# Dense feed-forward computed directly in transposed form, with hidden-state handshakes renumbered, and the expert overflow count moved in the vector queue

A Trainium2 kernel in raw Bass, reviewed for correctness before it was run.

## The reference

~~~python
import math
import jax, jax.numpy as jnp
from jax import lax
import numpy as np
D_MODEL = 1024
BATCH = 1
SEQ = 256
DEPTH = 2
PLE_DIM = 256
N_MIXERS = 2
N_EVEN = (DEPTH + 1) // 2
N_ODD = DEPTH // 2
DH = 64
N_HEADS = D_MODEL // (2 * DH)
QK_WIDTH = N_HEADS * 2 * DH
V_WIDTH = N_HEADS * 2 * DH
QKV_WIDTH = 2 * QK_WIDTH + V_WIDTH
ATTN_SCALE = 1.0 / math.sqrt(DH)
ROPE_THETA = 10000.0
Q_BLOCK = 128
POOL_WINDOWS = (2, 4, 8, 16)
N_GROUPS = len(POOL_WINDOWS)
GROUP_W = D_MODEL // N_GROUPS
D_FF = 2816
N_EXPERTS = 8
TOP_K = 2
D_FF_EXPERT = 3584
RMS_EPS = 1e-6
kernel_name = "hybrid_diffattn_pool_moe_ple"
def rms_norm(x, g, eps=RMS_EPS):
    xf = x.astype(jnp.float32)
    y = xf * lax.rsqrt(jnp.mean(xf * xf, axis=-1, keepdims=True) + eps)
    return (y * g.astype(jnp.float32)).astype(x.dtype)
def rope_tables(seq, dim):
    inv = 1.0 / (ROPE_THETA ** (jnp.arange(0, dim, 2, dtype=jnp.float32) / dim))
    ang = jnp.arange(seq, dtype=jnp.float32)[:, None] * inv[None, :]
    return jnp.cos(ang), jnp.sin(ang)
def apply_rope(x, cos, sin):
    c = cos[None, :, None, None, :].astype(x.dtype)
    s = sin[None, :, None, None, :].astype(x.dtype)
    x1, x2 = jnp.split(x, 2, axis=-1)
    return jnp.concatenate([x1 * c - x2 * s, x2 * c + x1 * s], axis=-1)
def diff_attention(xn, w_qkv, w_o, q_norm, k_norm, lq1, lk1, lq2, lk2, subln_g, lam_init):
    B, S, _ = xn.shape
    qkv = xn @ w_qkv
    q, k, v = jnp.split(qkv, [QK_WIDTH, 2 * QK_WIDTH], axis=-1)
    q = q.reshape(B, S, N_HEADS, 2, DH)
    k = k.reshape(B, S, N_HEADS, 2, DH)
    v = v.reshape(B, S, N_HEADS, 2 * DH)
    cos, sin = rope_tables(S, DH)
    q = apply_rope(rms_norm(q, q_norm), cos, sin)
    k = apply_rope(rms_norm(k, k_norm), cos, sin)
    lam = (jnp.exp(jnp.sum(lq1.astype(jnp.float32) * lk1.astype(jnp.float32)))
           - jnp.exp(jnp.sum(lq2.astype(jnp.float32) * lk2.astype(jnp.float32)))
           + lam_init)
    outs = []
    for blk in range(S // Q_BLOCK):
        q0 = blk * Q_BLOCK
        q1 = q0 + Q_BLOCK
        qb = q[:, q0:q1]
        kb = k[:, :q1]
        vb = v[:, :q1]
        s = jnp.einsum('bqhcd,bkhcd->bhcqk', qb, kb).astype(jnp.float32) * ATTN_SCALE
        mask = jnp.arange(q1)[None, :] <= jnp.arange(q0, q1)[:, None]
        s = jnp.where(mask, s, -jnp.inf)
        a = jax.nn.softmax(s, axis=-1)
        a = a[:, :, 0] - lam * a[:, :, 1]
        outs.append(jnp.einsum('bhqk,bkhe->bqhe', a.astype(vb.dtype), vb))
    o = jnp.concatenate(outs, axis=1)
    o = rms_norm(o, subln_g) * (1.0 - lam_init)
    return o.reshape(B, S, V_WIDTH) @ w_o
def pool_mixer(xn, w_pool, b_pool, scale):
    B, S, D = xn.shape
    xg = xn.reshape(B, S, N_GROUPS, GROUP_W).astype(jnp.float32)
    csum = jnp.cumsum(xg, axis=1)
    t = jnp.arange(S)
    outs = []
    for g, w in enumerate(POOL_WINDOWS):
        cg = csum[:, :, g]
        prev = jnp.pad(cg, ((0, 0), (w, 0), (0, 0)))[:, :S]
        cnt = jnp.minimum(t + 1, w).astype(jnp.float32)[None, :, None]
        outs.append((cg - prev) / cnt - xg[:, :, g])
    y = jnp.stack(outs, axis=2).astype(xn.dtype)
    y = jnp.einsum('bsgc,gce->bsge', y, w_pool) + b_pool
    return y.reshape(B, S, D) * scale
def swiglu(xn, w_gate, w_up, w_down):
    return (jax.nn.silu(xn @ w_gate) * (xn @ w_up)) @ w_down
def moe_swiglu(xn, w_router, w_gate, w_up, w_down):
    logits = (xn @ w_router).astype(jnp.float32)
    top_v, top_i = lax.top_k(logits, TOP_K)
    top_w = jax.nn.softmax(top_v, axis=-1)
    gates = jnp.sum(jax.nn.one_hot(top_i, N_EXPERTS, dtype=jnp.float32) * top_w[..., None], axis=-2)
    out = jnp.zeros_like(xn)
    for e in range(N_EXPERTS):
        ye = swiglu(xn, w_gate[e], w_up[e], w_down[e])
        out = out + gates[..., e:e + 1].astype(xn.dtype) * ye
    return out
def setup_inputs(seed: int = 0) -> dict:
    key = jax.random.key(seed)
    ks = iter(jax.random.split(key, 40))
    f32 = jnp.float32
    def w(shape, fan_in):
        return jax.random.normal(next(ks), shape, f32) * (fan_in ** -0.5)
    def gain(shape):
        return 1.0 + 0.02 * jax.random.normal(next(ks), shape, f32)
    return {
        "x": jax.random.normal(next(ks), (BATCH, SEQ, D_MODEL), f32),
        "p": jax.random.normal(next(ks), (DEPTH, BATCH, SEQ, PLE_DIM), f32),
        "norm_mix": gain((DEPTH, D_MODEL)),
        "norm_ffn": gain((DEPTH, D_MODEL)),
        "norm_ple": gain((DEPTH, D_MODEL)),
        "attn_w_qkv": w((N_EVEN, D_MODEL, QKV_WIDTH), D_MODEL),
        "attn_w_o": w((N_EVEN, V_WIDTH, D_MODEL), V_WIDTH),
        "attn_q_norm": gain((N_EVEN, DH)),
        "attn_k_norm": gain((N_EVEN, DH)),
        "attn_lambda_q1": 0.1 * jax.random.normal(next(ks), (N_EVEN, DH), f32),
        "attn_lambda_k1": 0.1 * jax.random.normal(next(ks), (N_EVEN, DH), f32),
        "attn_lambda_q2": 0.1 * jax.random.normal(next(ks), (N_EVEN, DH), f32),
        "attn_lambda_k2": 0.1 * jax.random.normal(next(ks), (N_EVEN, DH), f32),
        "attn_subln": gain((N_EVEN, 2 * DH)),
        "pool_w": w((N_ODD, N_GROUPS, GROUP_W, GROUP_W), GROUP_W),
        "pool_b": 0.02 * jax.random.normal(next(ks), (N_ODD, N_GROUPS, GROUP_W), f32),
        "pool_scale": 1.0 + 0.1 * jax.random.normal(next(ks), (N_ODD, D_MODEL), f32),
        "ffn_w_gate": w((N_EVEN, D_MODEL, D_FF), D_MODEL),
        "ffn_w_up": w((N_EVEN, D_MODEL, D_FF), D_MODEL),
        "ffn_w_down": w((N_EVEN, D_FF, D_MODEL), D_FF),
        "moe_router": w((N_ODD, D_MODEL, N_EXPERTS), D_MODEL),
        "moe_w_gate": w((N_ODD, N_EXPERTS, D_MODEL, D_FF_EXPERT), D_MODEL),
        "moe_w_up": w((N_ODD, N_EXPERTS, D_MODEL, D_FF_EXPERT), D_MODEL),
        "moe_w_down": w((N_ODD, N_EXPERTS, D_FF_EXPERT, D_MODEL), D_FF_EXPERT),
        "ple_w_proj": w((DEPTH, PLE_DIM, D_MODEL), PLE_DIM),
        "ple_w_gate": w((DEPTH, D_MODEL, D_MODEL), D_MODEL),
    }
def reference(x, p, norm_mix, norm_ffn, norm_ple,
              attn_w_qkv, attn_w_o, attn_q_norm, attn_k_norm,
              attn_lambda_q1, attn_lambda_k1, attn_lambda_q2, attn_lambda_k2, attn_subln,
              pool_w, pool_b, pool_scale,
              ffn_w_gate, ffn_w_up, ffn_w_down,
              moe_router, moe_w_gate, moe_w_up, moe_w_down,
              ple_w_proj, ple_w_gate):
    h = x
    for i in range(DEPTH):
        j = i // 2
        xn = rms_norm(h, norm_mix[i])
        if i % N_MIXERS == 0:
            lam_init = 0.8 - 0.6 * math.exp(-0.3 * i)
            mix = diff_attention(xn, attn_w_qkv[j], attn_w_o[j], attn_q_norm[j], attn_k_norm[j],
                                 attn_lambda_q1[j], attn_lambda_k1[j],
                                 attn_lambda_q2[j], attn_lambda_k2[j], attn_subln[j], lam_init)
        else:
            mix = pool_mixer(xn, pool_w[j], pool_b[j], pool_scale[j])
        h = h + mix
        xn = rms_norm(h, norm_ffn[i])
        if i % 2 == 0:
            ff = swiglu(xn, ffn_w_gate[j], ffn_w_up[j], ffn_w_down[j])
        else:
            ff = moe_swiglu(xn, moe_router[j], moe_w_gate[j], moe_w_up[j], moe_w_down[j])
        h = h + ff
        gate = jax.nn.sigmoid(rms_norm(h, norm_ple[i]) @ ple_w_gate[i])
        h = h + gate * (p[i].astype(h.dtype) @ ple_w_proj[i])
    return h
_drawn_inputs = setup_inputs
def setup_inputs(seed=0):
    import zlib
    import numpy as np
    out = dict(_drawn_inputs(seed))
    spreads = {}
    factors = {'norm_ple': 200.0,
     'attn_q_norm': 2.793,
     'attn_lambda_q1': 2.957,
     'attn_lambda_k1': 6.682,
     'attn_subln': 3.013,
     'pool_b': 19.354,
     'norm_ffn': 3.566,
     'attn_lambda_k2': 3.128,
     'pool_scale': 3.483}
    for name, (base, spread) in spreads.items():
        noise = np.random.default_rng([zlib.crc32(name.encode()), seed]).standard_normal(out[name].shape)
        drawn = base * np.exp(spread * noise) if base else spread * noise
        out[name] = __import__('jax').numpy.asarray(drawn.astype(out[name].dtype))
    for name, factor in factors.items():
        out[name] = (out[name] * factor).astype(out[name].dtype)
    return out
~~~

## The kernel before

This version passed the check below.

Parts that the change does not touch are left out, as marked.

~~~python
from contextlib import ExitStack
import concourse.bass as bass
from concourse import mybir
F32 = mybir.dt.float32
BF16 = mybir.dt.bfloat16
F32R = mybir.dt.float32r
I32 = mybir.dt.int32
U32 = mybir.dt.uint32
ALU = mybir.AluOpType
ACT = mybir.ActivationFunctionType
AX_X = mybir.AxisListType.X
P = 128
SEQ = 256
TT = SEQ // P
D = 1024
KD = D // P
DH = 64
HEADS = D // (2 * DH)
SUB = 2 * HEADS
NE = 8
FF = 2816
FE = 3584
PLE = 256
EPS = 1e-6
LAM_INIT = 0.2
SCALE = DH ** -0.5
MASKED = -1e30
UNIT = 2048
RAW = 7
SPLIT = 3
AHEAD = 2
U_QKV = 0
U_WO = 12
SHARED = (0, *range(2, 16), 56)
U_FFN = 16
JF = FF // 256
U_PLE0 = U_FFN + 3 * JF
U_POOL = U_PLE0 + 5
U_MOE = U_POOL + 1
FB = FE // 512
PER_EXPERT = 6 * FB
U_TURN = U_MOE + PER_EXPERT - 2
EXTRA = 3
U_WIDE = U_TURN - RAW - EXTRA
SLOTS = P
def trunk(nc, dram):
    ctx = ExitStack()
    with ctx:
        def sb(name, shape, dt=F32):
            return ctx.enter_context(nc.sbuf_tensor(name, shape, dt))
        def sem(name):
            return ctx.enter_context(nc.semaphore(name))
# ... lines 53 to 104 left out
        ps = ctx.enter_context(nc.psum_tensor("ps", [P, 8, 512], F32))
# ... lines 106 to 198 left out
        def load(eng, u, view, k=0):
# ... lines 200 to 203 left out
            if u >= RAW:
                before_it = ring(u) - RAW
                split_wait(eng, before_it if before_it < U_WIDE else before_it + EXTRA, k)
            eng.dma_start(dst, view).then_inc(landed[ring(u) % RAW], 16)
        def product(out, x, w, first, last):
            nc.tensor.matmul(out, x[0], w[0], start=first, stop=False)
            nc.tensor.matmul(out, x[0], w[1], start=False, stop=False)
            return nc.tensor.matmul(out, x[1], w[0], start=False, stop=last)
        def weights(u, c, n0, n, width):
            at = c * width + n0
            return w_hi[:, u % SPLIT, at:at + n], w_lo[:, u % SPLIT, at:at + n]
        def acts(c, tt):
            at = c * SEQ + tt * P
            return a_hi[:, at:at + P], a_lo[:, at:at + P]
        block = ctx.enter_context(nc.Block())
        @block.sync
        def _(sp):
# ... lines 221 to 294 left out
            with sp.Fori(1, NE) as it:
                load_expert(it, it - 1, it - 1)
            sp.wait_ge(more_ready, 1)
            extra = sp.value_load(more[0:1, 0:1], min_val=0, max_val=NE)
            with sp.If(extra > 0):
# ... lines 300 to 314 left out
        def dense_group(j):
            return U_FFN if j == 0 else U_FFN - 1 + 3 * j
        def dense_down(j):
            return U_PLE0 - 1 if j == JF - 1 else dense_group(j + 1) + 2
        def turn_unit(t0, f):
            return U_TURN + PER_EXPERT * (t0 - 1) + 6 * f + (2 if t0 == 0 and f == 0 else 0)
        XT_OF = {0: 0, 1: 1, 2: 2, 4: 3, 5: 4}
        NORM_BANKS = {n: (3, 4, 5, 6) if n == 5 else (4, 5, 6, 7) for n in XT_OF}
        PROJ_BANKS = ((0, 1, 2, 3), (0, 1, 2, 7))
        GATE_BANKS = ((4, 5, 6, 7), (3, 4, 5, 6))
        MEANS_AT = (3, 4, 7, 8)
        ROTATE_AT = (4, 5, 8, 9)
        WO_BANKS = ((1, 4), (2, 5))
        BUFS = 3
        BY_TILE, BY_HALF = ((0, 0), (0, 1), (1, 0), (1, 1)), ((0, 0), (1, 0), (0, 1), (1, 1))
        QUARTERS = {0: BY_TILE, 1: BY_HALF, 2: BY_TILE, 3: BY_HALF, 4: BY_TILE, 5: BY_TILE}
# ... lines 331 to 337 left out
        HEAD_TILES = TT * HEADS
# ... lines 339 to 341 left out
        def _(pe):
# ... lines 343 to 353 left out
            def tile512(u, half, bank, tt):
# ... lines 355 to 357 left out
                return last
            def block512(u, half, banks, k=0, norm=None, early=False):
                unit(u, k)
                for tt in range(TT):
                    if norm is not None:
                        pe.wait_ge(xt_lo_ready, 4 * XT_OF[norm] + 2 * tt + half + 1)
                    last = tile512(u, half, banks[tt], tt)
                    if early and tt == 0:
# ... lines 366 to 394 left out
            for nb in range(6):
                if nb == 2:
                    pe.wait_ge(xt_lo_ready, 4)
                if nb == 3:
                    pe.wait_ge(p_lo_ready, 2)
# ... lines 400 to 403 left out
                if nb == 1:
                    pe.wait_ge(xt_lo_ready, 4)
                    pe.wait_ge(p_landed, 32)
                    for layer in range(2):
# ... lines 408 to 459 left out
                    pe.wait_ge(o_normed, m + 1)
                    if m:
                        pe.wait_ge(o_lo_ready, m)
                    tt = m // 2
                    for h in range(4 * (m % 2), 4 * (m % 2) + 4):
                        last = nc.tensor.transpose(ps[:, 3, (h % 4) * P:(h % 4 + 1) * P],
                                                   qkv[:, tt, D + h * P:D + (h + 1) * P], ident[:, :])
                    last.then_inc(o_transposed, 1)
                if i in (HEAD_TILES, HEAD_TILES + 3, HEAD_TILES + 4):
                    n = (HEAD_TILES, HEAD_TILES + 3, HEAD_TILES + 4).index(i)
                    if n == 0:
                        pe.wait_ge(o_lo_ready, 2)
                    pe.wait_ge(exp_ready, 2 * (HEAD_TILES - 1))
                    unit(U_WO + n)
                    tile512(U_WO + n, n % 2, WO_BANKS[n // 2][0], 0)
            pe.wait_ge(o_lo_ready, 4)
            for n in range(3):
                tile512(U_WO + n, n % 2, WO_BANKS[n // 2][1], 1).then_inc(unit_used, 1)
            block512(U_WO + 3, 1, WO_BANKS[1], early=True)
            def transpose_hidden(g, k=0):
                pe.wait_ge(hidden_ready, g + 1 + FB * k)
                if g:
                    pe.wait_ge(ht_lo_ready, g + FB * k)
                for n in range(4):
                    src = (n % 2) * 256 + (n // 2) * P if g < JF else n * P
                    last = nc.tensor.transpose(ps[:, 2, n * P:(n + 1) * P], hidden[:, src:src + P], ident[:, :])
                last.then_inc(hidden_transposed, 1)
            def dense_in(j):
                for n, freed in ((0, silu_ready), (1, hidden_ready)):
                    u = dense_group(j) + n
                    unit(u)
                    if j:
                        pe.wait_ge(freed, j)
                    for tt in range(TT):
                        for c in range(KD):
                            if j == 0 and n == 0 and c % 4 == 0:
                                pe.wait_ge(xt_lo_ready, 4 * XT_OF[1] + 2 * tt + c // 4 + 1)
                            last = product(ps[:, n, 256 * tt:256 * tt + 256], acts(c, tt), weights(u, c, 0, 256, 256),
                                           c == 0, c == KD - 1)
                    last.then_inc(unit_used, 1)
            def dense_out(j):
                u = dense_down(j)
                unit(u)
                pe.wait_ge(ht_lo_ready, j + 1)
                for tt in range(TT):
                    for half in range(2):
                        for c in range(2):
                            at = c * SEQ + tt * P
                            last = product(ps[:, 4 + 2 * tt + half, :], (h_t_hi[:, at:at + P], h_t_lo[:, at:at + P]),
                                           weights(u, c, 512 * half, 512, D), j == 0 and c == 0, j == JF - 1 and c == 1)
                    if j == JF - 1 and tt == 0:
                        last.then_inc(tile0_used, 1)
                last.then_inc(unit_used, 1)
            transpose_norm(1)
            for j in range(JF):
                dense_in(j)
                if j:
                    dense_out(j - 1)
                transpose_hidden(j)
            dense_out(JF - 1)
            pe.wait_ge(p_lo_ready, 2)
            unit(U_PLE0)
            project(0, 0, U_PLE0)
            project(0, 1, U_PLE0).then_inc(unit_used, 1)
            transpose_norm(2)
            gates(0, U_PLE0 + 1)
            pe.wait_ge(bands_ready, 1)
            for g in range(4):
                if g % 2 == 0:
                    pe.wait_ge(rows_lo0, g // 2 + 1)
                    pe.wait_ge(rows_lo, g // 2 + 1)
                for c in (2 * g, 2 * g + 1):
                    at = SEQ * (c % 2)
                    first, own = slice(c * P, (c + 1) * P), slice(D + c * P, D + (c + 1) * P)
                    nc.tensor.matmul(ps[:, 4 + g, at:at + SEQ], a_hi[:, first], band_hi[:, g, :], start=True, stop=False)
                    nc.tensor.matmul(ps[:, 4 + g, at:at + SEQ], a_lo[:, first], band_hi[:, g, :], start=False, stop=False)
                    nc.tensor.matmul(ps[:, 4 + g, at:at + 16], a_hi[:, first], band_lo[:, g, :], start=False, stop=False)
                    nc.tensor.matmul(ps[:, 4 + g, at:at + SEQ], a_hi[:, own], band_own[:, g, :], start=False, stop=False)
                    last = nc.tensor.matmul(ps[:, 4 + g, at:at + SEQ], a_lo[:, own], band_own[:, g, :],
                                            start=False, stop=True)
# ... lines 540 to 557 left out
            for b in range(2):
                for tt in range(TT):
                    pe.wait_ge(xt_lo_ready, 4 * XT_OF[4] + 2 * tt + b + 1)
                for c in range(4 * b, 4 * b + 4):
                    x = a_hi[:, c * SEQ:(c + 1) * SEQ], a_lo[:, c * SEQ:(c + 1) * SEQ]
# ... lines 563 to 575 left out
            nc.tensor.matmul(ps[:, 1, 8:16], ones16[:, :], mask[:, 0, :], start=False, stop=True)
            nc.tensor.matmul(ps[:, 1, 16:24], ones16[:, :], mask[:, 2, :], start=True, stop=True).then_inc(counted, 1)
            def gather(t0, k=0):
                pe.wait_ge(pick_ready, t0 + 1 + k)
# ... lines 580 to 600 left out
            def down(u, f, half, g, k=0):
                unit(u, k)
                pe.wait_ge(ht_lo_ready, g + 1 + FB * k)
                for n in range(2):
                    for c in range(2):
# ... lines 606 to 610 left out
            def turn(t0, k=0):
                for f in range(FB):
                    u, g = turn_unit(t0, f), JF + FB * t0 + f
                    for n, freed in ((0, silu_ready), (1, hidden_ready)):
                        for half in range(2):
# ... lines 616 to 618 left out
                            if half == 0:
                                pe.wait_ge(freed, g + FB * k)
                            for c in range(4):
                                at = (4 * half + c) * P
# ... lines 623 to 649 left out
            turn(0)
            pe.wait_ge(more_ready, 1)
            extra = pe.value_load(more[0:1, 0:1], min_val=0, max_val=NE)
            turns = extra + (NE - 1)
# ... lines 654 to 666 left out
        def _(act):
            def used(u, k=0):
                act.wait_ge(unit_used, u + 1 + PER_EXPERT * k)
            def square_norm(n, k=0):
# ... lines 671 to 680 left out
            def transposed_hi(n, quarters=range(4)):
                for q in quarters:
                    tt, b = q // 2, q % 2
                    act.wait_ge(xs_transposed, 4 * XT_OF[n] + q + 1)
                    nc.scalar.activation(quarter(a_hi, tt, b), bank4(NORM_BANKS[n][q]), ACT.Copy).then_inc(xt_hi_ready, 1)
            def sigmoids(layer, n, u, k=0):
                for tt in range(TT):
                    q = 2 * n + tt
                    if n == 1 and tt == 0:
                        act.wait_ge(tile0_used, 3 if layer == 0 else 5)
                    else:
                        used(u, k)
# ... lines 693 to 702 left out
            for u in range(U_QKV, U_WO):
# ... lines 704 to 709 left out
                for tt in range(TT):
                    nc.scalar.activation(qkv[:, tt, 512 * nb:512 * nb + 512], ps[:, 2 * (nb % 4) + tt, :],
                                         ACT.Copy).then_inc(block_copied, 1)
                if nb == 2:
                    act.wait_ge(small_landed, 144)
                    nc.scalar.activation(router_hi[:, 0:KD * NE], router[:, :], ACT.Copy).then_inc(router_hi_ready, 1)
                    act.wait_ge(lam_summed, 1)
                    nc.scalar.activation(lam_sum[:, :], lam_sum[:, :], ACT.Exp).then_inc(lam_exp, 1)
                if nb in (1, 3):
                    for m in (nb - 1, nb):
# ... lines 720 to 726 left out
                        if m == 0:
                            for layer in range(2):
                                act.wait_ge(p_transposed, layer + 1)
                                nc.scalar.activation(p_t_hi[:, layer, :], ps[:, 6 + layer, :],
                                                     ACT.Copy).then_inc(p_hi_ready, 1)
                if nb >= 4:
                    s = nb - 4
                    for pair in range(4):
# ... lines 735 to 739 left out
                        src = ps[:, 4 + pair, :].rearrange("p (h t s) -> p h t s", h=2, t=TT)
                        nc.scalar.activation(dst, src, ACT.Copy).then_inc(qk_t_copied, 1)
            for i in range(HEAD_TILES + 9):
                if 3 <= i < HEAD_TILES + 3:
# ... lines 744 to 747 left out
                    nc.scalar.activation(probs_t[:, j % 2, 0:keys_of(j)], ps[:, 4 + j % 2, 0:keys_of(j)],
                                         ACT.Copy).then_inc(probs_t_copied, 1)
                if i < HEAD_TILES:
                    b, nk = i % BUFS, keys_of(i)
# ... lines 752 to 760 left out
                if i >= 7 and (i - 7) % 4 == 0 and i < HEAD_TILES + 4:
                    m = (i - 7) // 4
                    act.wait_ge(av_ready, 4 * (m + 1))
                    at = D + 512 * (m % 2)
                    nc.scalar.activation(qkv[:, m // 2, at:at + 512], ps[:, 6 + m % 2, :], ACT.Copy).then_inc(av_copied, 1)
                if i >= 7 and (i - 7) % 4 < 2 and i < HEAD_TILES + 5:
                    m, part = (i - 7) // 4, (i - 7) % 4
                    for h in (2 * part, 2 * part + 1):
                        nc.scalar.activation(y_hi[:, h * P:(h + 1) * P], ps[:, 6 + m % 2, h * P:(h + 1) * P], ACT.Square,
                                             accum_out=mean_sq[:, 80 + 4 * m + h:81 + 4 * m + h]).then_inc(o_squares, 1)
                if i >= 12 and (i - 12) % 4 == 0:
                    m = (i - 12) // 4
                    act.wait_ge(o_transposed, m + 1)
                    nc.scalar.activation(quarter(a_hi, m // 2, m % 2), bank4(3), ACT.Copy,
                                         scale=sub_gain[:, 0:1]).then_inc(o_hi_ready, 1)
                if i == HEAD_TILES + 1:
                    split_hi(U_WO + AHEAD)
            for u in range(U_WO + 1, U_FFN):
                split_hi(u + AHEAD)
            def silus(g, u, k=0):
                used(u, k)
                if g:
                    act.wait_ge(hidden_ready, g + FB * k)
                nc.scalar.activation(silu, ps[:, 0, :], ACT.Silu).then_inc(silu_ready, 1)
            def hidden_hi(g, k=0):
                act.wait_ge(hidden_transposed, g + 1 + FB * k)
                nc.scalar.activation(h_t_hi[:, :], ps[:, 2, :], ACT.Copy).then_inc(ht_hi_ready, 1)
            square_norm(1)
            transposed_hi(1)
            for j in range(JF):
                u = dense_group(j)
                split_hi(u + AHEAD)
                silus(j, u)
                split_hi(u + 1 + AHEAD)
                if j:
                    split_hi(u + 2 + AHEAD)
                hidden_hi(j)
            split_hi(dense_down(JF - 1) + AHEAD)
            square_norm(2)
            split_hi(U_PLE0 + AHEAD)
            transposed_hi(2)
            for n in range(2):
                split_hi(U_PLE0 + 1 + 2 * n + AHEAD)
                split_hi(U_PLE0 + 2 + 2 * n + AHEAD)
                sigmoids(0, n, U_PLE0 + 2 + 2 * n)
            square_norm(3)
            for q in range(4):
                act.wait_ge(xs_ready, 4 * 3 + q + 1)
                nc.scalar.activation(a_hi[:, 512 * q:512 * q + 512], xs_flat[:, 512 * q:512 * q + 512],
                                     ACT.Copy).then_inc(rows_hi, 1)
            for g in range(4):
                act.wait_ge(pooled, g + 1 if g < 2 else 4)
                nc.scalar.activation(pool_half(y_hi, a_hi, g), ps[:, 4 + g, :], ACT.Copy).then_inc(pool_hi, 1)
            split_hi(U_POOL + AHEAD)
            square_norm(4)
            transposed_hi(4)
            split_hi(U_MOE + AHEAD)
            act.wait_ge(routed, 1)
            nc.scalar.activation(logits_t, ps[0:NE, 0, 0:SEQ], ACT.Copy).then_inc(logits_t_ready, 1)
            act.wait_ge(gap_ready, 1)
            nc.scalar.activation(top_w[:, :, 1:2], top_w[:, :, 0:1], ACT.Exp).then_inc(gap_exp, 1)
            def tokens_hi(t, k=0):
                for b in range(2):
                    act.wait_ge(gathered, 2 * (t + k) + b + 1)
                    nc.scalar.activation(xe_hi[:, 512 * b:512 * b + 512], ps[:, 5 + b, :],
                                         ACT.Copy).then_inc(xe_hi_ready, 1)
            def result_hi(u, k=0):
                used(u, k)
                nc.scalar.activation(y_hi[:, :].rearrange("p (b n) -> p b n", b=2), ps[:, 3:5, :],
                                     ACT.Copy).then_inc(y_hi_ready, 1)
            def turn(t0, k=0):
                for f in range(FB):
# ... lines 833 to 848 left out
            turn(0)
            act.wait_ge(more_ready, 1)
            extra = act.value_load(more[0:1, 0:1], min_val=0, max_val=NE)
            turns = extra + (NE - 1)
# ... lines 853 to 866 left out
        def _(dve):
            chain = [0]
            def then(ins):
                chain[0] += 1
                ins.then_inc(dve_chain, 1)
                dve.wait_ge(dve_chain, chain[0])
            def used(u, k=0):
                dve.wait_ge(unit_used, u + 1 + PER_EXPERT * k)
            def norm_rows(n):
# ... lines 876 to 882 left out
                for q in range(4):
# ... lines 884 to 887 left out
                    nc.vector.scalar_tensor_tensor(out=xs[:, tt, cols], in0=resid[:, tt, cols], scalar=rstd[:, 8 + tt:9 + tt],
                                                   in1=gain_bc[n % 2][:, cols], op0=ALU.mult,
                                                   op1=ALU.mult).then_inc(xs_ready, 1)
                    if q == 0:
                        mean(1)
            def transposed_lo(n, quarters=range(4)):
                for q in quarters:
                    tt, b = q // 2, q % 2
                    dve.wait_ge(xt_hi_ready, 4 * XT_OF[n] + q + 1)
                    nc.vector.tensor_tensor(quarter(a_lo, tt, b), bank4(NORM_BANKS[n][q]),
                                            quarter(a_hi, tt, b).bitcast(F32), ALU.subtract).then_inc(xt_lo_ready, 1)
            def mean_of(at, n, width):
                return nc.vector.tensor_scalar(mean_sq[:, at:at + n], mean_sq[:, at:at + n], 1.0 / width, EPS,
# ... lines 901 to 906 left out
            def small_inputs():
                dve.wait_ge(small_landed, 144)
                nc.vector.tensor_tensor(lam_prod[:, 0, :], lam_in[:, 0, :], lam_in[:, 1, :], ALU.mult)
                then(nc.vector.tensor_tensor(lam_prod[:, 1, :], lam_in[:, 2, :], lam_in[:, 3, :], ALU.mult))
                nc.vector.tensor_reduce(lam_sum[:, :], lam_prod[:, :, :], AX_X, ALU.add).then_inc(lam_summed, 1)
                for s in range(2):
                    for n, (angle, half) in enumerate(((0, 0), (1, 1), (0, 1), (1, 0))):
# ... lines 914 to 919 left out
            def embeddings_lo():
                for layer in range(2):
                    dve.wait_ge(p_hi_ready, layer + 1)
                    nc.vector.tensor_tensor(p_t_lo[:, layer, :], ps[:, 6 + layer, :], p_t_hi[:, layer, :].bitcast(F32),
                                            ALU.subtract).then_inc(p_lo_ready, 1)
            def router_and_lambda():
                dve.wait_ge(router_hi_ready, 1)
                nc.vector.tensor_tensor(router_lo[:, 0:KD * NE], router[:, :], router_hi[:, 0:KD * NE].bitcast(F32),
                                        ALU.subtract).then_inc(router_lo_ready, 1)
                dve.wait_ge(lam_exp, 1)
                then(nc.vector.tensor_tensor(neg_lam[:, :], lam_sum[:, 1:2], lam_sum[:, 0:1], ALU.subtract))
# ... lines 931 to 937 left out
            def rotate(m):
# ... lines 939 to 945 left out
                nc.vector.tensor_tensor(x, x, rstd[:, at:at + SUB].unsqueeze(2).to_broadcast([P, SUB, DH]),
                                        ALU.mult).then_inc(qk_normed, 1)
                dve.wait_ge(qk_normed, m + 1)
                t = turned[0].rearrange("p (g d) -> p g d", g=SUB)
# ... lines 950 to 968 left out
            def softmax_end(j):
# ... lines 970 to 975 left out
                nc.vector.scalar_tensor_tensor(out=probs[:, b, 0:nk], in0=probs[:, b, 0:nk], scalar=esum[:, b, 2:3],
                                               in1=second, op0=ALU.mult, op1=ALU.add).then_inc(probs_ready, 1)
            for i in range(HEAD_TILES + 9):
                if i < HEAD_TILES:
# ... lines 980 to 984 left out
                    nc.vector.tensor_scalar(smax[:, b, 2:4], smax[:, b, 0:2], -SCALE, None,
                                            ALU.mult).then_inc(shift_ready, 1)
                if 1 <= i < HEAD_TILES + 1:
                    softmax_end(i - 1)
# ... lines 989 to 992 left out
                if i >= 10 and (i - 10) % 4 == 0 and (i - 10) // 4 < 4:
# ... lines 994 to 997 left out
                    scale = rstd[:, 80 + 4 * m:84 + 4 * m].unsqueeze(2).to_broadcast([P, 4, 2 * DH])
                    nc.vector.tensor_tensor(o, o, scale, ALU.mult).then_inc(o_normed, 1)
                if i >= 12 and (i - 12) % 4 == 0:
                    m = (i - 12) // 4
                    dve.wait_ge(o_hi_ready, m + 1)
                    nc.vector.scalar_tensor_tensor(out=quarter(a_lo, m // 2, m % 2), in0=bank4(3), scalar=sub_gain[:, 0:1],
                                                   in1=quarter(a_hi, m // 2, m % 2).bitcast(F32), op0=ALU.mult,
                                                   op1=ALU.subtract).then_inc(o_lo_ready, 1)
                if i == HEAD_TILES + 1:
                    split_lo(U_WO + AHEAD)
            for u in range(U_WO + 1, U_FFN):
                split_lo(u + AHEAD)
                if u % 2:
                    nb = (u - U_WO) // 2
                    for tt in range(TT):
                        if nb == 1 and tt == 0:
                            dve.wait_ge(tile0_used, 1)
                        else:
                            used(u)
                        r = resid[:, tt, 512 * nb:512 * nb + 512]
                        nc.vector.tensor_tensor(r, r, ps[:, WO_BANKS[nb][tt], :], ALU.add).then_inc(resid_ready, 1)
            def hiddens(g, u, k=0):
                used(u, k)
                dve.wait_ge(silu_ready, g + 1 + FB * k)
                if g:
                    dve.wait_ge(hidden_transposed, g + FB * k)
                nc.vector.tensor_tensor(hidden, silu, ps[:, 1, :], ALU.mult).then_inc(hidden_ready, 1)
            def hidden_lo(g, k=0):
                dve.wait_ge(ht_hi_ready, g + 1 + FB * k)
                nc.vector.tensor_tensor(h_t_lo[:, :], ps[:, 2, :], h_t_hi[:, :].bitcast(F32),
                                        ALU.subtract).then_inc(ht_lo_ready, 1)
            norm_rows(1)
            transposed_lo(1)
            for j in range(JF):
                u = dense_group(j)
                split_lo(u + AHEAD)
                split_lo(u + 1 + AHEAD)
                hiddens(j, u + 1)
                if j:
                    split_lo(u + 2 + AHEAD)
                hidden_lo(j)
            split_lo(dense_down(JF - 1) + AHEAD)
            for tt in range(TT):
                if tt == 0:
                    dve.wait_ge(tile0_used, 2)
                else:
                    used(dense_down(JF - 1))
                for half in range(2):
                    r = resid[:, tt, 512 * half:512 * half + 512]
                    nc.vector.tensor_tensor(r, r, ps[:, 4 + 2 * tt + half, :], ALU.add).then_inc(resid_ready, 1)
            def add_gated(layer, n):
                for tt in range(TT):
                    q = 2 * n + tt
                    dve.wait_ge(sig_ready, 4 * layer + q + 1)
                    nc.vector.tensor_tensor(sig[tt], sig[tt], ps[:, PROJ_BANKS[layer][2 * tt + n], :],
                                            ALU.mult).then_inc(projected, 1)
                    dve.wait_ge(projected, 4 * layer + q + 1)
                    r = resid[:, tt, 512 * n:512 * n + 512]
                    nc.vector.tensor_tensor(r, r, sig[tt], ALU.add).then_inc(resid_ready, 1)
            norm_rows(2)
            split_lo(U_PLE0 + AHEAD)
            transposed_lo(2)
# ... lines 1060 to 1064 left out
            for q in (2, 3):
                cols = slice(512 * q, 512 * q + 512)
                dve.wait_ge(rows_hi, q + 1)
                nc.vector.tensor_tensor(a_lo[:, cols], xs_flat[:, cols], a_hi[:, cols].bitcast(F32),
                                        ALU.subtract).then_inc(rows_lo, 1)
            for g in range(4):
                dve.wait_ge(pool_hi, g + 1)
                nc.vector.tensor_tensor(pool_half(y_lo, a_lo, g), ps[:, 4 + g, :], pool_half(y_hi, a_hi, g).bitcast(F32),
                                        ALU.subtract).then_inc(pool_lo, 1)
            split_lo(U_POOL + AHEAD)
            for q in range(4):
# ... lines 1076 to 1086 left out
            dve.wait_ge(logits_ready, 1)
            then(nc.vector.tensor_copy(logits[:, :, :].rearrange("p t e -> p (t e)"), ps[:, 2, 0:TT * NE]))
            for tt in range(TT):
                then(nc.vector.max(top_v[:, tt, :], logits[:, tt, :]))
                then(nc.vector.max_index(top_i[:, tt, :], top_v[:, tt, :], logits[:, tt, :]))
            nc.vector.tensor_tensor(top_w[:, :, 0:1], top_v[:, :, 1:2], top_v[:, :, 0:1],
                                    ALU.subtract).then_inc(gap_ready, 1)
            then(nc.vector.tensor_copy(top_f[:, :, :], top_i[:, :, :]))
            for tt in range(TT):
                for n in range(2):
                    last = nc.vector.tensor_scalar(chose[:, tt, n, :], iota_expert[:, :], top_f[:, tt, n:n + 1], None,
                                                   ALU.is_equal)
            then(last)
            then(nc.vector.tensor_tensor(mask[:, 0:TT, :], chose[:, :, 0, :], chose[:, :, 1, :], ALU.add))
            nc.vector.tensor_tensor(mask[:, 2, :], mask[:, 0, :], mask[:, 1, :], ALU.add).then_inc(mask_ready, 1)
            dve.wait_ge(counted, 1)
            nc.vector.memset(place[:, :, 2 * NE:2 * NE + 1], -1.0)
            then(nc.vector.scalar_tensor_tensor(out=place[:, :, 0:NE],
                                                in0=ps[:, 1, 0:TT * NE].rearrange("p (t e) -> p t e", t=TT), scalar=1.0,
                                                in1=mask[:, 0:TT, :], op0=ALU.add, op1=ALU.mult))
            then(nc.vector.tensor_scalar(place[:, :, 0:NE], place[:, :, 0:NE], 1.0, None, ALU.subtract))
            then(nc.vector.tensor_scalar(place[:, :, NE:2 * NE], place[:, :, 0:NE], float(SLOTS), None, ALU.subtract))
            then(nc.vector.tensor_reduce(tokens[:, 0:1], ps[:, 1, 2 * NE:3 * NE], AX_X, ALU.max))
            nc.vector.tensor_scalar(more[:, :], tokens[:, 0:1], float(SLOTS), float(NE), ALU.is_gt,
                                    ALU.mult).then_inc(more_ready, 1)
            def picks(t, k=0):
                if t:
                    dve.wait_ge(pick_transposed, t + k)
                for tt in range(TT):
                    last = nc.vector.tensor_scalar(pick[:, tt * SLOTS:(tt + 1) * SLOTS], iota_slot[:, :],
                                                   place[:, tt, bass.ds(t + k, 1)], None, ALU.is_equal)
                last.then_inc(pick_ready, 1)
            def tokens_lo(t, k=0):
                for b in range(2):
                    dve.wait_ge(xe_hi_ready, 2 * (t + k) + b + 1)
                    cols = slice(512 * b, 512 * b + 512)
                    nc.vector.tensor_tensor(xe_lo[:, cols], ps[:, 5 + b, :], xe_hi[:, cols].bitcast(F32),
                                            ALU.subtract).then_inc(xe_lo_ready, 1)
            def result_lo(t, k=0):
                dve.wait_ge(y_hi_ready, t + 1 + k)
                nc.vector.tensor_tensor(y_lo[:, :].rearrange("p (b n) -> p b n", b=2), ps[:, 3:5, :],
                                        y_hi[:, :].bitcast(F32).rearrange("p (b n) -> p b n", b=2),
                                        ALU.subtract).then_inc(y_lo_ready, 1)
            def add_result(q, t, k=0):
                tt, half = q // 2, q % 2
                dve.wait_ge(scattered, 4 * (t + k) + q + 1)
                r = resid[:, tt, 512 * half:512 * half + 512]
                nc.vector.scalar_tensor_tensor(out=r, in0=ps[:, 5 + q % 2, :], scalar=gate[:, tt, bass.ds(t + k, 1)],
                                               in1=r, op0=ALU.mult, op1=ALU.add).then_inc(added, 1)
            picks(0)
            dve.wait_ge(gap_exp, 1)
            then(nc.vector.tensor_scalar(top_w[:, :, 2:3], top_w[:, :, 1:2], 1.0, None, ALU.add))
            then(nc.vector.reciprocal(top_w[:, :, 2:3], top_w[:, :, 2:3]))
            then(nc.vector.tensor_tensor(top_w[:, :, 3:4], top_w[:, :, 1:2], top_w[:, :, 2:3], ALU.mult))
            for tt in range(TT):
                for at in (0, NE):
                    last = nc.vector.tensor_scalar(gate[:, tt, at:at + NE], chose[:, tt, 0, :], top_w[:, tt, 2:3], None,
                                                   ALU.mult)
            then(last)
            for tt in range(TT):
                for at in (0, NE):
                    last = nc.vector.scalar_tensor_tensor(out=gate[:, tt, at:at + NE], in0=chose[:, tt, 1, :],
                                                          scalar=top_w[:, tt, 3:4], in1=gate[:, tt, at:at + NE],
                                                          op0=ALU.mult, op1=ALU.add)
            then(last)
            tokens_lo(0)
            def turn(t0, k=0):
                for f in range(FB):
                    u, g = turn_unit(t0, f), JF + FB * t0 + f
                    for n in range(0 if f or t0 else 1, 4):
                        split_lo(u + n + AHEAD, k)
                    hiddens(g, u + 3, k)
# ... lines 1159 to 1196 left out
        def _(pool):
# ... lines 1198 to 1242 left out
            def rotate_half(m):
# ... lines 1244 to 1250 left out
                nc.gpsimd.tensor_tensor(turned[1].rearrange("p (g d) -> p g d", g=SUB), x1,
                                        rope_g[:, s, tt, 3, :].unsqueeze(1).to_broadcast([P, SUB, 32]),
                                        ALU.mult).then_inc(qk_half, 1)
            for u in range(U_QKV, U_WO):
                if u + AHEAD in SHARED:
# ... lines 1256 to 1294 left out
            pool.wait_ge(bias_landed, 16)
            nc.gpsimd.tensor_tensor(bias_bc, bias_bc, scale_bc, ALU.mult).then_inc(mixer_scaled, 1)
            load_wait(pool, U_POOL)
            w = raw_slot(U_POOL).rearrange("p (g c e) -> p g c e", g=4, c=2)
            scale = scale_bc.rearrange("p (g e) -> p g e", g=4).unsqueeze(2).to_broadcast([P, 4, 2, 256])
            nc.gpsimd.tensor_tensor(w, w, scale, ALU.mult).then_inc(mixer_scaled, 1)
            norm_root(2)
            norm_root(3)
            for q in range(2):
                cols = slice(512 * q, 512 * q + 512)
                pool.wait_ge(rows_hi, q + 1)
                nc.gpsimd.tensor_tensor(a_lo[:, cols], xs_flat[:, cols], a_hi[:, cols].bitcast(F32),
                                        ALU.subtract).then_inc(rows_lo0, 1)
            for q in range(4):
                r, half = resid[:, q // 2, 512 * (q % 2):512 * (q % 2) + 512], slice(512 * (q % 2), 512 * (q % 2) + 512)
# ... lines 1310 to 1314 left out
_INS = ["x", "p", "norm_mix", "norm_ffn", "norm_ple", "attn_w_qkv", "attn_w_o", "attn_q_norm", "attn_k_norm",
# ... lines 1316 to 1318 left out
def kernel(**inputs):
# ... lines 1320 to 1329 left out
    for key, a in arrays.items():
        dram[key[3:-5]] = nc.dram_tensor(key, a.shape, mybir.dt.from_np(a.dtype), kind="ExternalInput").ap()
    dram["out"] = nc.dram_tensor("out_0_dram", (1, SEQ, D), F32, kind="ExternalOutput").ap()
# ... lines 1333 to 1336 left out
~~~

## The change

The dense SwiGLU now uses the weight tile as the stationary operand and the 256 tokens as the moving one, so gate and up come out with feature columns on partitions. The hidden state is then already in the layout that the down projection needs, and the PE transposes through PSUM bank 2 go away for the dense groups. ScalarE and VectorE split `hidden` straight from SBUF into `h_t_hi` and `h_t_lo`, and `hidden_transposed` now counts only expert turns. Separately, `picks(0)` is issued before the overflow bookkeeping (`place` second half, `tokens`, `more`), so the first gather can start sooner.

~~~diff
--- before.py
+++ after.py
@@ -477,26 +477,25 @@
                 tile512(U_WO + n, n % 2, WO_BANKS[n // 2][1], 1).then_inc(unit_used, 1)
             block512(U_WO + 3, 1, WO_BANKS[1], early=True)
             def transpose_hidden(g, k=0):
                 pe.wait_ge(hidden_ready, g + 1 + FB * k)
-                if g:
-                    pe.wait_ge(ht_lo_ready, g + FB * k)
+                pe.wait_ge(ht_lo_ready, g + FB * k)
                 for n in range(4):
-                    src = (n % 2) * 256 + (n // 2) * P if g < JF else n * P
-                    last = nc.tensor.transpose(ps[:, 2, n * P:(n + 1) * P], hidden[:, src:src + P], ident[:, :])
+                    last = nc.tensor.transpose(ps[:, 2, n * P:(n + 1) * P], hidden[:, n * P:(n + 1) * P], ident[:, :])
                 last.then_inc(hidden_transposed, 1)
             def dense_in(j):
                 for n, freed in ((0, silu_ready), (1, hidden_ready)):
                     u = dense_group(j) + n
                     unit(u)
                     if j:
                         pe.wait_ge(freed, j)
-                    for tt in range(TT):
+                    for half in range(2):
                         for c in range(KD):
-                            if j == 0 and n == 0 and c % 4 == 0:
-                                pe.wait_ge(xt_lo_ready, 4 * XT_OF[1] + 2 * tt + c // 4 + 1)
-                            last = product(ps[:, n, 256 * tt:256 * tt + 256], acts(c, tt), weights(u, c, 0, 256, 256),
-                                           c == 0, c == KD - 1)
+                            if j == 0 and n == 0 and half == 0 and c % 4 == 0:
+                                pe.wait_ge(xt_lo_ready, 4 * XT_OF[1] + 3 + c // 4)
+                            at = c * SEQ
+                            last = product(ps[:, n, SEQ * half:SEQ * half + SEQ], weights(u, c, P * half, P, 256),
+                                           (a_hi[:, at:at + SEQ], a_lo[:, at:at + SEQ]), c == 0, c == KD - 1)
                     last.then_inc(unit_used, 1)
             def dense_out(j):
                 u = dense_down(j)
                 unit(u)
@@ -514,9 +513,8 @@
             for j in range(JF):
                 dense_in(j)
                 if j:
                     dense_out(j - 1)
-                transpose_hidden(j)
             dense_out(JF - 1)
             pe.wait_ge(p_lo_ready, 2)
             unit(U_PLE0)
             project(0, 0, U_PLE0)
@@ -782,9 +780,9 @@
                 if g:
                     act.wait_ge(hidden_ready, g + FB * k)
                 nc.scalar.activation(silu, ps[:, 0, :], ACT.Silu).then_inc(silu_ready, 1)
             def hidden_hi(g, k=0):
-                act.wait_ge(hidden_transposed, g + 1 + FB * k)
+                act.wait_ge(hidden_transposed, g - JF + 1 + FB * k)
                 nc.scalar.activation(h_t_hi[:, :], ps[:, 2, :], ACT.Copy).then_inc(ht_hi_ready, 1)
             square_norm(1)
             transposed_hi(1)
             for j in range(JF):
@@ -793,9 +791,12 @@
                 silus(j, u)
                 split_hi(u + 1 + AHEAD)
                 if j:
                     split_hi(u + 2 + AHEAD)
-                hidden_hi(j)
+                act.wait_ge(hidden_ready, j + 1)
+                if j:
+                    used(dense_down(j - 1))
+                nc.scalar.activation(h_t_hi[:, :], hidden, ACT.Copy).then_inc(ht_hi_ready, 1)
             split_hi(dense_down(JF - 1) + AHEAD)
             square_norm(2)
             split_hi(U_PLE0 + AHEAD)
             transposed_hi(2)
@@ -1018,10 +1019,10 @@
                         nc.vector.tensor_tensor(r, r, ps[:, WO_BANKS[nb][tt], :], ALU.add).then_inc(resid_ready, 1)
             def hiddens(g, u, k=0):
                 used(u, k)
                 dve.wait_ge(silu_ready, g + 1 + FB * k)
-                if g:
-                    dve.wait_ge(hidden_transposed, g + FB * k)
+                if g > JF:
+                    dve.wait_ge(hidden_transposed, g - JF + FB * k)
                 nc.vector.tensor_tensor(hidden, silu, ps[:, 1, :], ALU.mult).then_inc(hidden_ready, 1)
             def hidden_lo(g, k=0):
                 dve.wait_ge(ht_hi_ready, g + 1 + FB * k)
                 nc.vector.tensor_tensor(h_t_lo[:, :], ps[:, 2, :], h_t_hi[:, :].bitcast(F32),
@@ -1034,9 +1035,11 @@
                 split_lo(u + 1 + AHEAD)
                 hiddens(j, u + 1)
                 if j:
                     split_lo(u + 2 + AHEAD)
-                hidden_lo(j)
+                dve.wait_ge(ht_hi_ready, j + 1)
+                nc.vector.tensor_tensor(h_t_lo[:, :], hidden, h_t_hi[:, :].bitcast(F32),
+                                        ALU.subtract).then_inc(ht_lo_ready, 1)
             split_lo(dense_down(JF - 1) + AHEAD)
             for tt in range(TT):
                 if tt == 0:
                     dve.wait_ge(tile0_used, 2)
@@ -1104,12 +1107,8 @@
             then(nc.vector.scalar_tensor_tensor(out=place[:, :, 0:NE],
                                                 in0=ps[:, 1, 0:TT * NE].rearrange("p (t e) -> p t e", t=TT), scalar=1.0,
                                                 in1=mask[:, 0:TT, :], op0=ALU.add, op1=ALU.mult))
             then(nc.vector.tensor_scalar(place[:, :, 0:NE], place[:, :, 0:NE], 1.0, None, ALU.subtract))
-            then(nc.vector.tensor_scalar(place[:, :, NE:2 * NE], place[:, :, 0:NE], float(SLOTS), None, ALU.subtract))
-            then(nc.vector.tensor_reduce(tokens[:, 0:1], ps[:, 1, 2 * NE:3 * NE], AX_X, ALU.max))
-            nc.vector.tensor_scalar(more[:, :], tokens[:, 0:1], float(SLOTS), float(NE), ALU.is_gt,
-                                    ALU.mult).then_inc(more_ready, 1)
             def picks(t, k=0):
                 if t:
                     dve.wait_ge(pick_transposed, t + k)
                 for tt in range(TT):
@@ -1133,8 +1132,12 @@
                 r = resid[:, tt, 512 * half:512 * half + 512]
                 nc.vector.scalar_tensor_tensor(out=r, in0=ps[:, 5 + q % 2, :], scalar=gate[:, tt, bass.ds(t + k, 1)],
                                                in1=r, op0=ALU.mult, op1=ALU.add).then_inc(added, 1)
             picks(0)
+            nc.vector.tensor_scalar(place[:, :, NE:2 * NE], place[:, :, 0:NE], float(SLOTS), None, ALU.subtract)
+            then(nc.vector.tensor_reduce(tokens[:, 0:1], ps[:, 1, 2 * NE:3 * NE], AX_X, ALU.max))
+            nc.vector.tensor_scalar(more[:, :], tokens[:, 0:1], float(SLOTS), float(NE), ALU.is_gt,
+                                    ALU.mult).then_inc(more_ready, 1)
             dve.wait_ge(gap_exp, 1)
             then(nc.vector.tensor_scalar(top_w[:, :, 2:3], top_w[:, :, 1:2], 1.0, None, ALU.add))
             then(nc.vector.reciprocal(top_w[:, :, 2:3], top_w[:, :, 2:3]))
             then(nc.vector.tensor_tensor(top_w[:, :, 3:4], top_w[:, :, 1:2], top_w[:, :, 2:3], ALU.mult))
~~~

## The check

The check is the build for the chip, then a run in the instruction-level simulator with its race detector on. The run must end, and the outputs must be finite and agree with the reference within bounds. The ways it can end:

A. it passes
B. a data race: two accesses to the same memory (SBUF, PSUM or DRAM) that nothing orders, a PSUM bank conflict among them
C. a semaphore race: a wait that different increments can meet, or an increment or clear that is not ordered with a wait and can change what the wait sees
D. deadlock or hang: instructions wait on each other for ever, whether the build finds the cycle, the simulator stops, or the run times out
E. NaN or inf turns up in an output or on the way
F. wrong values: finite, but they differ from the reference by more than the check allows
G. a read of memory that was never written or still holds another tile's data, or an access out of bounds
H. the build refuses the kernel: no space, an operand or instruction that the hardware rules do not allow, or a check of the builder such as low-precision accumulation
I. the chip stops the program with an error

## The review, before the run

**Layout.** The old transpose put tile `tt`, chunk `c` at `c*256 + tt*128`. The new product writes `ps[:, n, SEQ * half : ...]` from weight columns `P * half`, so chunk `half` and token `t` land at `half*256 + t`. `dense_out` reads `c * SEQ + tt * P`, which matches. `product` still sums hi·hi, hi·lo and lo·hi. The stationary operand is 128×128, the moving one 128×256, and each output stays inside one bank.

**PSUM groups.** Half 0 finishes before half 1 raises `start`. The PSUM page says such a start clears written-bits over the whole bank and leaves data alone, so half 0 survives. The old code had the same two-group pattern.

**First-trip wait.** `transposed_lo` counts in order (0,0), (0,1), (1,0), (1,1). Chunks 0–3 of both tiles need 3 increments and chunks 4–7 need 4. With `XT_OF[1] = 1` the waits are 7 and 8, which is correct.

**Banks 0 and 1.** They are protected by `pe.wait_ge(freed, j)` on `silu_ready` and `hidden_ready`. The removed transpose is not needed for this.

**`h_t_hi` / `h_t_lo` reuse.** ACT waits `hidden_ready >= j+1` and `used(dense_down(j - 1))`, so the earlier down projection has finished reading. DVE waits `ht_hi_ready >= j+1` and inherits that order. PE waits `ht_lo_ready >= j+1`, which covers both halves.

**Deadlock.** The PE unit order is 16, 17, 18, 19, 20, 21, 22, 23 … 45, 46, 47, 48. At trip j, ACT waits for unit u+2. PE needs `split(u+2)`, issued at the top of that trip, and `ht_lo_ready >= j` from the previous trip. ACT's next split, u+5, needs unit u+2 released anyway. No cycle appears.

**`hidden`.** DVE writes it, and ACT and DVE read it. The same-engine read after write is closed through `hidden_ready`, ACT, then `ht_hi_ready`. ACT's read precedes the next write because DVE waited on `ht_hi_ready`. DVE's own read in the `h_t_lo` subtraction precedes the next `hiddens` write only by program order. No semaphore loops back, since `dense_in(j+1)` runs before `dense_out(j)`. This place deserves the least trust. It is write-after-read on one in-order queue with two splits between, and the VectorE page's stale-data case is read-after-write. It should be accepted.

**`hidden_transposed`.** With `JF = 11` and `FB = 7`, turn 0 raises it from 1 to 7.
- `hidden_hi(g)` waits `g - JF + 1`, so 1 for the first group.
- `hiddens` skips `g == JF` and then waits `g - JF`.
- The unit numbering implies that loop turns use `t0 >= 1`, so the skip applies only to the static first turn.
- `ht_lo_ready >= 11` at the first expert transpose is met by the dense trips.

An omitted line still using the old count would hang, but none is visible.

**Later writers of the `hidden` memory.** If `sig` shares it, ACT first passes `square_norm(2)`. That needs `resid_ready`, which DVE raises after its last `h_t_lo`.

**Moved overflow count.** `tensor_reduce` now reads `ps[:, 1, 16:24]` after `pick_ready` is raised, so PE may already be in `gather(0)`. The gathered tokens go to banks 5 and 6. The next visible writer of bank 1 is the up projection of turn 0. Its `hidden_ready >= 11` is already met and gives no protection. Its operand `xe_lo` does, because `tokens_lo(0)` follows the reduce and its chain wait in DVE order. The pick transpose bank is not shown. Banks 0–6 all have roles during a turn, so bank 7 is the natural one.

`place[:, :, NE:2 * NE]` carries no wait of its own. The following `then(...)` covers it before any later `picks`, and `picks(0)` reads only column 0. `tokens` is waited on before `more`.

**Numerics and rules.** The three terms and the hi/lo split are unchanged. A ScalarE copy from SBUF into the rounded dtype and an SBUF subtraction both exist already for `rows_hi` and `rows_lo`. All operands start at partition 0.

Chances: A 84%, B 7%, C 1%, D 3%, E 0.5%, F 2.5%, G 0.5%, H 1%, I 0.5%.

Forecast: A

## The result

The version failed with a data race.

~~~text
RaceCondition: Single-core race (core 0)
WRITE(tmp) without proper synchronization with prior op READ(tmp) which is DVE instruction #204, but this WRITE is only synchronized with DVE instructions through #203.
Prior Instruction I-6568 : DVE TensorTensor wait:S[ht_hi_ready]>=1 out=[dt.float32r@h_t_lo_set:[[512, 128], [1, 512]]] in=[dt.float32@tmp_set:[[2048, 128], [1, 512]], dt.float32@h_t_hi_set:[[512, 128], [1, 512]]] op=AluOpType.subtract  update:S[ht_lo_ready]++1
Current Instruction I-6575 : DVE TensorTensor wait:S[silu_ready]>=2 out=[dt.float32@tmp_set:[[2048, 128], [1, 512]]] in=[dt.float32@tmp_set+512:[[2048, 128], [1, 512]], dt.float32@ps_set+512:[[4096, 128], [1, 512]]] op=AluOpType.mult  update:S[hidden_ready]++1
~~~

## The repair

A later version passed the same check. Against the failing version:

~~~diff
--- before.py
+++ after.py
@@ -1016,18 +1016,20 @@
                         else:
                             used(u)
                         r = resid[:, tt, 512 * nb:512 * nb + 512]
                         nc.vector.tensor_tensor(r, r, ps[:, WO_BANKS[nb][tt], :], ALU.add).then_inc(resid_ready, 1)
             def hiddens(g, u, k=0):
                 used(u, k)
                 dve.wait_ge(silu_ready, g + 1 + FB * k)
                 if g > JF:
                     dve.wait_ge(hidden_transposed, g - JF + FB * k)
+                elif g:
+                    dve.wait_ge(ht_lo_ready, g)
                 nc.vector.tensor_tensor(hidden, silu, ps[:, 1, :], ALU.mult).then_inc(hidden_ready, 1)
             def hidden_lo(g, k=0):
                 dve.wait_ge(ht_hi_ready, g + 1 + FB * k)
                 nc.vector.tensor_tensor(h_t_lo[:, :], ps[:, 2, :], h_t_hi[:, :].bitcast(F32),
                                         ALU.subtract).then_inc(ht_lo_ready, 1)
             norm_rows(1)
             transposed_lo(1)
             for j in range(JF):
                 u = dense_group(j)
~~~

## Why

**The fault.** In the new dense trips VectorE reads `hidden` and later overwrites it, and no semaphore orders the overwrite after the read. The read is the new line `nc.vector.tensor_tensor(h_t_lo[:, :], hidden, h_t_hi[:, :].bitcast(F32),`. The write is `nc.vector.tensor_tensor(hidden, silu, ps[:, 1, :], ALU.mult)` of the next trip.

In the older version the dense trips read `hidden` on the PE, and `hiddens` waited for `hidden_transposed` to reach `g` before overwriting it. The change moved the readers to ScalarE and VectorE and restricted that wait to `if g > JF:`. Nothing took its place for VectorE's read in the dense groups; ScalarE's read is covered by `ht_hi_ready`.

**Counting out the message.** The read waits for `ht_hi_ready` to reach `j + 1`, printed as 1, so it is trip 0. The write waits for `silu_ready` to reach `g + 1`, printed as 2, so it is `hiddens(1, ...)` in trip 1. The buffer is `tmp`. The write starts at offset 0, which is `hidden`, and its first input at `tmp_set+512` is `silu`.

`hiddens` puts two waits before this write, and neither carries the trip-0 subtract:

- `silu_ready >= 2` comes from `silus(1, ...)` on ScalarE. That waits for `hidden_ready >= 1`, which VectorE's first multiply raises. In trip 0 that multiply stands immediately before the subtract, because the third split is skipped. This fits "synchronized with DVE instructions through #203" with the subtract as #204.
- `used(u, k)` is called with `dense_group(1) + 1`, which is unit 19. The PE releases it in `dense_in(1)`, which waits on `silu_ready` and `hidden_ready`. The first PE wait on `ht_lo_ready` in the dense trips is in `dense_out(0)`, and that follows `dense_in(1)` in the PE code.

The subtract's only increment is `ht_lo_ready`, and no printed wait on it precedes this write. The same gap exists between each dense trip and the next, up to `g = 10`. By `hiddens(3)`, the PE's in-order path has covered the subtract of trip 1, but never that of the trip just before the write. For `g = JF` the PE has passed `dense_out(JF - 1)`, which waits for `ht_lo_ready` to reach 11, before it starts the expert turn.

**The repair.** `elif g: dve.wait_ge(ht_lo_ready, g)` makes VectorE wait until its subtract of group `g - 1` has completed. This is a real edge from the reader's completion to the writer, so it cures the ordering fault. It cannot block itself, because the increment comes from an earlier instruction in the same queue. The wait is needed for `g` from 1 to 10 and is redundant at `g = 11`. It also reaches no expert group above `JF`, where the PE is again the reader and `hidden_transposed` does the ordering.

Nothing else differs between the failing and the passing version. The transposed products, the `XT_OF` wait, the renumbered `hidden_transposed` counts and the moved overflow count therefore needed no change to pass; of the `hidden_transposed` edits, the dropped wait for the dense groups is the one with a part in the failure.

**Not settled.** The tool's message names one pair, so the later trips are inferred from the code. The numbering of #203 is read from code order, since the bodies of `split_lo` and `unit` are left out.

## On a chip

Nothing shown settles whether a chip would give wrong data. The Trainium skill's page "VectorE: DVE Perf Modes" measures stale reads between consecutive same-engine instructions only for a read after a write, whereas this is a write after a read. The calls to `split_lo` and two semaphore waits stand between the two, so harm looks unlikely, but the missing edge itself is real.

## The review in hindsight

The review found the exact pair. It wrote that the subtraction "precedes the next `hiddens` write only by program order" and that "No semaphore loops back", called it the place deserving the least trust, and then closed it with "It should be accepted." It gave A 84% and B 7%.

The wrong step was to take one in-order queue as an ordering that the check accepts. The support offered was that two splits stand between and that the skill's stale-data case is a read after a write. Both bear on what the chip might do, not on whether the race detector sees an ordering.

The code pointed the other way. `then(ins)` increments `dve_chain` and waits for it on the same engine, and `add_gated` waits for its own `projected` before using `sig[tt]` again. Most of those places are reads after writes, but they show that this kernel adds a semaphore there even between two instructions of VectorE's own queue. The old `dve.wait_ge(hidden_transposed, g + FB * k)` guarded exactly this overwrite, and the diff removes it for dense groups while adding a VectorE reader. An edge removed and not replaced, with the review's own finding that none exists, should have decided for B.

The rest of its tracing is consistent with the repaired version passing.

## What to carry to other kernels

When a change moves a buffer's reader to another engine, find the wait that used to guard the next overwrite and name the increment that now stands for the new reader's completion. Check this for a reader on the writer's own engine too: the race detector here refused a VectorE write after a VectorE read that only queue order separated. When a review finds that no semaphore orders a VectorE write after an earlier VectorE read of the same bytes, count that as a likely fault under this check.
